# A change to a kernel

A Trainium2 kernel in raw Bass. Each change is traced through the code before it is run; then its result is given, and at the end why.

## The inputs

From the reference program:

~~~python
D_MODEL = 1024
BATCH = 1
SEQ = 256
DEPTH = 1
DEC_BATCH = 1
DEC_SEQ = 64
PAST_LEN = 512
CHUNK = 64
Q_BLOCK = 128
FOX_HD = 64
FOX_HEADS = (D_MODEL // 2) // FOX_HD
FOX_W = FOX_HEADS * FOX_HD
DIFF_HD = 64
DIFF_HEADS = (D_MODEL // 2) // (2 * DIFF_HD)
DIFF_W = DIFF_HEADS * 2 * DIFF_HD
MIX_WIDTH = FOX_W + DIFF_W
OFF_FQ = 0
OFF_FK = OFF_FQ + FOX_W
OFF_FV = OFF_FK + FOX_W
OFF_FF = OFF_FV + FOX_W
OFF_DQ = OFF_FF + FOX_HEADS
OFF_DK = OFF_DQ + DIFF_W
OFF_DV = OFF_DK + DIFF_W
IN_COLS = OFF_DV + DIFF_W
NUM_BUCKETS = 32
MAX_DISTANCE = 128
N_EXPERTS = 32
TOP_K = 4
D_FF = D_MODEL
SWIGLU_LIMIT = 7.0
SWIGLU_ALPHA = 1.702
PLE_DIM = 256
NORM_EPS = 1e-6
SUBLN_EPS = 1e-5
NEG_INF = -1e30
FORGET_BIAS_INIT = 2.0
kernel_name = "fox_diff_hybrid_moe_stream_step"
_drawn_inputs = setup_inputs
def setup_inputs(seed: int = 0) -> dict:
    key = jax.random.key(seed)
    ks = iter(jax.random.split(key, 40))
    f32 = jnp.float32
    def nrm(shape, scale=1.0):
        return jax.random.normal(next(ks), shape, f32) * scale
    inp = {}
    inp["x_prompt"] = nrm((BATCH, SEQ, D_MODEL))
    inp["x_sample"] = nrm((DEC_BATCH, DEC_SEQ, D_MODEL))
    inp["p_prompt"] = nrm((DEPTH, BATCH, SEQ, PLE_DIM))
    inp["p_sample"] = nrm((DEPTH, DEC_BATCH, DEC_SEQ, PLE_DIM))
    inp["cache_fox_k"] = nrm((DEPTH, DEC_BATCH, PAST_LEN, FOX_HEADS, FOX_HD))
    inp["cache_fox_v"] = nrm((DEPTH, DEC_BATCH, PAST_LEN, FOX_HEADS, FOX_HD))
    inp["cache_fox_logf"] = jax.nn.log_sigmoid(FORGET_BIAS_INIT + nrm((DEPTH, DEC_BATCH, PAST_LEN, FOX_HEADS)))
    inp["cache_diff_k"] = nrm((DEPTH, DEC_BATCH, PAST_LEN, DIFF_HEADS, 2, DIFF_HD))
    inp["cache_diff_v"] = nrm((DEPTH, DEC_BATCH, PAST_LEN, DIFF_HEADS, 2 * DIFF_HD))
    inp["g_mix"] = 1.0 + nrm((DEPTH, D_MODEL), 0.02)
    inp["w_in"] = nrm((DEPTH, D_MODEL, IN_COLS), D_MODEL ** -0.5)
    inp["b_forget"] = FORGET_BIAS_INIT + nrm((DEPTH, FOX_HEADS), 0.1)
    inp["diff_lambda"] = nrm((DEPTH, 4, DIFF_HD), 0.1)
    inp["diff_subln_g"] = 1.0 + nrm((DEPTH, 2 * DIFF_HD), 0.02)
    inp["rel_bias_table"] = nrm((NUM_BUCKETS, DIFF_HEADS), 0.1)
    inp["w_o"] = nrm((DEPTH, MIX_WIDTH, D_MODEL), MIX_WIDTH ** -0.5)
    inp["g_ffn"] = 1.0 + nrm((DEPTH, D_MODEL), 0.02)
    inp["w_router"] = nrm((DEPTH, D_MODEL, N_EXPERTS), D_MODEL ** -0.5)
    inp["b_router"] = nrm((DEPTH, N_EXPERTS), 0.01)
    inp["w_gate"] = nrm((DEPTH, N_EXPERTS, D_MODEL, D_FF), D_MODEL ** -0.5)
    inp["b_gate"] = nrm((DEPTH, N_EXPERTS, D_FF), 0.01)
    inp["w_up"] = nrm((DEPTH, N_EXPERTS, D_MODEL, D_FF), D_MODEL ** -0.5)
    inp["b_up"] = nrm((DEPTH, N_EXPERTS, D_FF), 0.01)
    inp["w_down"] = nrm((DEPTH, N_EXPERTS, D_FF, D_MODEL), D_FF ** -0.5)
    inp["b_down"] = nrm((DEPTH, N_EXPERTS, D_MODEL), 0.01)
    inp["g_ple"] = 1.0 + nrm((DEPTH, D_MODEL), 0.02)
    inp["w_ple_gate"] = nrm((DEPTH, D_MODEL, D_MODEL), D_MODEL ** -0.5)
    inp["w_ple_proj"] = nrm((DEPTH, PLE_DIM, D_MODEL), PLE_DIM ** -0.5)
    inp["g_final"] = 1.0 + nrm((D_MODEL,), 0.02)
    return inp
def setup_inputs(seed=0):
    import zlib
    import numpy as np
    out = dict(_drawn_inputs(seed))
    spreads = {}
    factors = {'b_gate': 8.0, 'b_up': 8.0, 'b_down': 8.0, 'g_ple': 44.966, 'g_final': 7.454}
    for name, (base, spread) in spreads.items():
        noise = np.random.default_rng([zlib.crc32(name.encode()), seed]).standard_normal(out[name].shape)
        drawn = base * np.exp(spread * noise) if base else spread * noise
        out[name] = jnp.asarray(drawn.astype(out[name].dtype))
    for name, factor in factors.items():
        out[name] = (out[name] * factor).astype(out[name].dtype)
    return out
~~~

## The kernel

This version passes the check below. Parts that the changes do not touch are left out, as marked.

~~~python
from contextlib import ExitStack
import itertools
import math
import numpy as np
import concourse.bass as bass
from concourse import mybir
F32 = mybir.dt.float32
BF16 = mybir.dt.bfloat16
I32 = mybir.dt.int32
U32 = mybir.dt.uint32
ALU = mybir.AluOpType
ACT = mybir.ActivationFunctionType
AXX = mybir.AxisListType.X
P = 128
D = 1024
DC = D // P
SEQ, DEC, PAST = 256, 64, 512
NTOK = SEQ + DEC
ROWS = [128, 128, 64]
COL = [64, 192, 0]
NT = 3
FH, HD = 8, 64
DH = 4
GW = 512
# ... lines 25 to 30 left out
NE, TOPK = 32, 4
# ... lines 32 to 34 left out
SLOTS = 64
RUNS = NTOK // SLOTS
EXTRA = NTOK * TOPK // (SLOTS + 1) + 1
STATIC = 4
DOUBLES = (6, 18)
ND = len(DOUBLES)
BASE = NE + ND
RIDERS = tuple(d + k + 1 for k, d in enumerate(DOUBLES))
ITEMS = BASE + EXTRA
COLS = ITEMS + 2
FAR = 4096
# ... lines 46 to 52 stand in the diff
SW = 960
BC = [(512, 640), (384, 640), (0, 576)]
BW = 640
# ... lines 56 to 69 left out
def build(nc, A, O):
    ctx = ExitStack()
    with ctx:
        def sb(name, shape, dt=F32):
            return ctx.enter_context(nc.sbuf_tensor(name, shape, dt))
        def sem(name):
            return ctx.enter_context(nc.semaphore(name))
        ps = ctx.enter_context(nc.psum_tensor("ps", [P, 8, 512], F32))
        psf = ps[:, :, :].rearrange("p b n -> p (b n)")
        ring = sb("ring", [P, RING, DC * 512])
        X = sb("X", [P, NT, D])
        H = sb("H", [P, NT, D])
        hT = sb("hT", [P, DC, NTOK])
        area = sb("area", [P, 9216])
# ... lines 84 to 99 left out
        S = ring[:, 1, 0:4 * SW].rearrange("p (b n) -> p b n", b=4)
# ... lines 101 to 105 left out
        def cut(n):
            nonlocal a
            a += n
            return area[:, a - n:a]
        tokT = cut(GW).rearrange("p (c n s) -> p c n s", c=QC, n=2)
        actT = cut(GW).rearrange("p (c n s) -> p c n s", c=QC, n=2)
        tok_rows, gate, sig, up, act, yrow = [cut(GW) for _ in range(6)]
# ... lines 113 to 117 left out
        pick = cut(NT * SLOTS).rearrange("p (t n) -> p t n", t=NT)
        iota_s = cut(SLOTS)
        posm = cut(NT * NE).rearrange("p (t n) -> p t n", t=NT)
# ... lines 121 to 123 left out
        iota_e = cut(NE)
        L = cut(NT * NE).rearrange("p (t n) -> p t n", t=NT)
        masks = cut(TOPK * NT * NE).rearrange("p (k t n) -> p k t n", k=TOPK, t=NT)
        mask = masks[:, TOPK - 1]
        first = cut(COLS)
# ... lines 129 to 137 left out
        tokT_2 = cut(GW).rearrange("p (c n s) -> p c n s", c=QC, n=2)
        score, order, swap = cut(NE), cut(NE), cut(NE)
        here, there = cut(NE), cut(NE)
        two = cut(8)
        moved = cut(4)
# ... lines 143 to 149 stand in the diff
        grow = sb("grow", [24, P])
        gT = sb("gT", [P, 24])
        wff = sb("wff", [P, DC, FH])
# ... lines 153 to 161 left out
        ss = sb("ss", [P, 4, NT])
# ... lines 163 to 171 left out
        topf = sb("topf", [P, NT, 8])
        w4 = sb("w4", [P, NT, TOPK])
# ... lines 174 to 176 left out
        rowi = sb("rowi", [P, 1], U32)
        far = sb("far", [P, 1])
        gE = sb("gE", [P, 2, QC])
        itemtab = sb("itemtab", [1, COLS], I32)
        loadtab = sb("loadtab", [1, COLS], I32)
        two_i = sb("two_i", [P, 8], U32)
        cnti = sb("cnti", [1, 1], I32)
        bvec = ring[0:DH, 2, 3072:3840]
        zvec = ring[0:DH, 1, 0:768]
        squares_of = ring[:, 2, 3072:4096].rearrange("p (t n) -> p t n", t=2)
# ... lines 187 to 200 stand in the diff
        rscr = nc.dram_tensor("rel_by_distance", [DH, P, 769], F32, kind="Internal").ap()
        x_in, g_in, small_in, vc_in, ff_in, tab_in = [sem(n) for n in ("x_in", "g_in", "small_in", "vc_in", "ff_in", "tab_in")]
        kc_in = [sem("kc_in0"), sem("kc_in1")]
        bias_in, bias_part, rel_out, rel_rows, rel_in, out_dma = [sem(n) for n in ("bias_in", "bias_part", "rel_out", "rel_rows", "rel_in", "out_dma")]
        wqk = [sem(f"wqk{i}") for i in range(CHUNK_SLOTS)]
        wv_in, wout_in = sem("wv_in"), sem("wout_in")
        consts = sem("consts")
        logs_out, logs_in = sem("logs_out"), [sem("logs_in0"), sem("logs_in1")]
        dve_seq, act_seq, pool_seq = sem("dve_seq"), sem("act_seq"), sem("pool_seq")
        sumsq, rstd_ok, rows_ok = sem("sumsq"), sem("rstd_ok"), sem("rows_ok")
        gT_ps, gT_sb = sem("gT_ps"), sem("gT_sb")
        hT_ps, hT_sb = sem("hT_ps"), sem("hT_sb")
        kc_ps, kc_sb = sem("kc_ps"), sem("kc_sb")
        ff_ps, zabs, lse, lf_ok = sem("ff_ps"), sem("zabs"), sem("lse"), sem("lf_ok")
        ct_ps, ct_sb = sem("ct_ps"), sem("ct_sb")
        u_ps, u_sb = sem("u_ps"), sem("u_sb")
        kr_ps, kr_sb = sem("kr_ps"), sem("kr_sb")
        s_ps, s_sb, exp_ok, prob_ok = sem("s_ps"), sem("s_sb"), sem("exp_ok"), sem("prob_ok")
        pt_ps, pt_sb, o_ps, o_sb = sem("pt_ps"), sem("pt_sb"), sem("o_ps"), sem("o_sb")
        sub_ss, sub_rstd, mixed_ok = sem("sub_ss"), sem("sub_rstd"), sem("mixed_ok")
        wo_ps, x1_ok = sem("wo_ps"), sem("x1_ok")
        hn_ps, hn_sb = sem("hn_ps"), sem("hn_sb")
        lg_ps, mask_ok, pos_ps, need_ps, top_ok, w_exp = sem("lg_ps"), sem("mask_ok"), sem("pos_ps"), sem("need_ps"), sem("top_ok"), sem("w_exp")
        y_out = sem("y_out")
        items_ok, scatter_turn = sem("items_ok"), sem("scatter_turn")
        wst = [sem(f"wst{i}") for i in range(RING)]
        piece_used = sem("piece_used")
        pick_ok, sel_ok, rows_ps, num_ps, rows_sb, rownum_ok = [sem(n) for n in ("pick_ok", "sel_ok", "rows_ps", "num_ps", "rows_sb", "rownum_ok")]
# ... lines 229 to 234 stand in the diff
        yg = [[sem(f"yg{i}_{k}") for k in range(TOPK)] for i in range(NT)]
        x2_ok, pT_ps, pT_sb, pj_ps, pj_sb, gt_ps, tg_ok, x3_ok = [sem(n) for n in ("x2_ok", "pT_ps", "pT_sb", "pj_ps", "pj_sb", "gt_ps", "tg_ok", "x3_ok")]
        block = ctx.enter_context(nc.Block())
        OFF_D = OFF_FF + FH
        OFF = {(1, "q"): OFF_D, (1, "k"): OFF_D + GW, (1, "v"): OFF_D + 2 * GW, (0, "q"): 0, (0, "k"): GW, (0, "v"): 2 * GW}
# ... lines 240 to 274 left out
        def lin(i, m, a=0):
            reg, c, step = i
            return c * m + a if reg is None else reg * (step * m) + (c * m + a)
        def item(i, d=0):
            return (i[0], i[1] + d, i[2])
        def at(c):
            return (None, c, 1)
# ... lines 282 to 290 stand in the diff
        def down(tile, n):
            return tile[n * SLOTS:(n + 1) * SLOTS, :]
        @block.sync
        def _(sp):
            sp.dma_start(X[:, 0:2, :], A["x_prompt"][0].rearrange("(t p) n -> p t n", p=P)).then_inc(x_in, 16)
            sp.dma_start(X[0:DEC, 2, :], A["x_sample"][0]).then_inc(x_in, 16)
            for x, n in enumerate(("cache_fox_k", "cache_diff_k")):
                sp.dma_start(kcache[x], A[n].rearrange(RE[n], p=P)).then_inc(kc_in[x], 16)
            sp.dma_start(wff[:, :, :], w_in[:, :, OFF_FF:OFF_FF + FH]).then_inc(ff_in, 16)
            sp.dma_start(LC[:, :, :], A["cache_fox_logf"][0, 0].rearrange("(t p) h -> p t h", p=P)).then_inc(ff_in, 16)
# ... lines 301 to 304 left out
            def load_values(x):
                sp.dma_start(wv, w_in[:, :, OFF[x, "v"]:OFF[x, "v"] + GW]).then_inc(wv_in, 16)
# ... lines 307 to 311 left out
            for x, n in enumerate(("cache_fox_v", "cache_diff_v")):
                sp.dma_start(vcache[x], A[n].rearrange(RE[n], p=P)).then_inc(vc_in, 16)
            def load(e, s, slot):
                src = wexp[s // 2][bass.ds(e, 1), s % 2].rearrange("a p c n -> (a p) c n") if not isinstance(e, int) else wexp[s // 2][e, s % 2]
                sp.dma_start(piece4(slot), src).then_inc(wst[slot], 16)
            def load_logs(h):
                if h >= 2:
                    sp.wait_ge(s_sb, 2 * DH + h - 1)
                sp.dma_start(logs[:, h % 2, :], cscr[h:h + 1, :].to_broadcast([P, KEYS])).then_inc(logs_in[h % 2], 16)
            sp.wait_ge(ct_sb, 1)
            sp.dma_start(cscr[:, :], CT).then_inc(logs_out, 16)
# ... lines 323 to 328 stand in the diff
                sp.wait_ge(u_ps, CHUNKS[k - CHUNK_SLOTS] + 1)
                load_chunk(k)
            for h in range(2, FH):
                load_logs(h)
            sp.wait_ge(u_ps, len(PRODUCTS))
            for h in range(2):
                sp.dma_start(wout[h], w_o[:, :, h * GW:(h + 1) * GW]).then_inc(wout_in, 16)
            sp.wait_ge(kr_ps, 8)
# ... lines 337 to 342 stand in the diff
            sp.wait_ge(o_ps, NO)
            for q in (1, 2, 5, 6, 7):
                load(q // PPI, q % PPI, q)
# ... lines 346 to 351 stand in the diff
            sp.wait_ge(items_ok, 1)
            def loaded(i):
                return sp.value_load(loadtab[0:1, bass.ds(lin(i, 1), 1)], min_val=0, max_val=NE - 1)
            def load_all(ld):
                e = loaded(ld)
                for s in range(PPI):
                    sp.wait_ge(piece_used, lin(ld, PPI, s + 1 - RING))
                    load(e, s, slot_of(ld[1] * PPI + s))
# ... lines 360 to 392 stand in the diff
            sp.wait_ge(rows_ok, 3 * NT + 1)
            sp.dma_start(O["y_sample"][0], H[0:DEC, 2, :]).then_inc(y_out, 16)
            sp.wait_ge(y_out, 32)
        @block.gpsimd
        def _(pool):
# ... lines 398 to 408 left out
            tri(ident[:, :], 0, P, ALU.is_equal, 0.0).then_inc(consts, 1)
# ... lines 410 to 430 left out
            ranges, first = t5_ranges()
            for b, lo, hi in ranges:
                lo, hi = lo - first, hi - first + 1
                last = g.tensor_scalar(bvec[:, lo:hi], zvec[:, lo:hi], tabT[:, b:b + 1], None, ALU.add)
# ... lines 435 to 440 stand in the diff
            g.dma_start(relb, skew).then_inc(rel_in, 16)
            pool.wait_ge(lf_ok, 1)
            g.dma_start(O["logf_p"][0, 0].rearrange("(t p) n -> p t n", p=P), LF[:, 0:2, :]).then_inc(out_dma, 16)
            g.dma_start(O["logf_s"][0, 0], LF[0:DEC, 2, :]).then_inc(out_dma, 16)
# ... lines 445 to 448 left out
            for x, nm in ((0, "fv"), (1, "dv")):
                g.dma_start(O[nm + "_p"][0, 0].rearrange("(t p) h -> p t h", p=P), vnew[x][:, 0:2, :]).then_inc(out_dma, 16)
                g.dma_start(O[nm + "_s"][0, 0], vnew[x][0:DEC, 2, :]).then_inc(out_dma, 16)
            pool.wait_ge(kr_sb, 16)
            for x, nm in ((0, "fk"), (1, "dk")):
                g.dma_start(O[nm + "_p"][0, 0].rearrange("(t p) h -> p t h", p=P), krow[x][:, 0:2, :]).then_inc(out_dma, 16)
                g.dma_start(O[nm + "_s"][0, 0], krow[x][0:DEC, 2, :]).then_inc(out_dma, 16)
# ... lines 456 to 466 left out
            for h in range(2):
                ins = g.memset(down(far[:, :], h), float(2 * FAR + h))
            ins.then_inc(consts, 1)
            pool.wait_ge(consts, 3)
            for t in range(NT):
                norm_power(1, t)
# ... lines 473 to 480 stand in the diff
                g.indirect_dma_start(out=yscr[:, :], out_offset=bass.IndirectOffsetOnAxis(ap=rowi[:, 0:1], axis=0),
                                     in_=yrow, in_offset=None, bounds_check=2 * NTOK * TOPK - 1,
                                     oob_is_err=False).then_inc(y_dma, 16)
                pool.wait_ge(y_dma, i * 16 + 16)
# ... lines 485 to 489 left out
        def _(act_e):
            s = nc.scalar
            n = 0
            def link(ins):
# ... lines 494 to 496 left out
                act_e.wait_ge(act_seq, n)
            for i, nm in enumerate(("g_mix", "g_ffn", "g_ple")):
                s.dma_start(grow[8 * i:8 * i + 8, :], A[nm][0].rearrange("(c p) -> c p", p=P)).then_inc(g_in, 16)
            with nc.allow_non_contiguous_dma(reason="128 table entries, transposed"):
# ... lines 501 to 507 stand in the diff
                    s.activation(hT[:, c, :], ps[:, c, 0:NTOK], ACT.Copy, scale=gT[:, 8 * gi + c:8 * gi + c + 1]).then_inc(hT_sb, 1)
            act_e.wait_ge(x_in, 32)
            for t in range(NT):
                squares(0, t)
            s.dma_start(bf[:, :], A["b_forget"].to_broadcast([P, FH])).then_inc(small_in, 16)
            s.dma_start(dlam, A["diff_lambda"].rearrange("a b c -> a (b c)").to_broadcast([P, 4 * HD])).then_inc(small_in, 16)
            s.dma_start(subg[:, :], A["diff_subln_g"].to_broadcast([P, P])).then_inc(small_in, 16)
            s.dma_start(br[:, :], A["b_router"].to_broadcast([P, NE])).then_inc(small_in, 16)
            s.dma_start(gE[:, :, :], A["g_ffn"][0].rearrange("(h p c) -> p h c", h=2, c=QC)).then_inc(small_in, 16)
            s.dma_start(wr[:, :, :], A["w_router"][0].rearrange("(c p) n -> p c n", p=P)).then_inc(small_in, 16)
            act_e.wait_ge(gT_sb, 1)
            evac_T(0, 0)
            act_e.wait_ge(zabs, 1)
            act_e.wait_ge(consts, 2)
            link(s.activation(z[:, 2, :], z[:, 1, :], ACT.Exp, scale=-1.0))
            s.activation(z[:, 3, :], z[:, 2, :], ACT.Ln, bias=ones[:, 0:1]).then_inc(lse, 1)
            def evac_product(i):
                x, kind, m = PRODUCTS[i]
                act_e.wait_ge(u_ps, i + 1)
# ... lines 527 to 591 left out
            for t in range(NT):
                r = ROWS[t]
                act_e.wait_ge(top_ok, t + 1)
                s.activation(w4[0:r, t, :], top[0:r, t, 0:TOPK], ACT.Exp, bias=wsum[0:r, 0, t:t + 1],
                             accum_out=wsum[0:r, 1, t:t + 1]).then_inc(w_exp, 1)
# ... lines 597 to 599 left out
            def gate_sigmoid(i):
                act_e.wait_ge(g_sb, lin(i, 1, 1))
                s.activation(sig, gate, ACT.Sigmoid, scale=ALPHA).then_inc(sig_ok, 1)
            def act_columns(i):
                act_e.wait_ge(actT_ps, lin(i, 1, 1))
                s.activation(actT.rearrange("p c n s -> p (c n s)"), ps[:, ACT_BANK, :], ACT.Copy).then_inc(actT_ok, 1)
            def down_rows(i):
                act_e.wait_ge(yrow_free, lin(i, 1, 1))
                s.activation(yrow, ps[:, Y_BANK, :], ACT.Copy).then_inc(y_sb, 1)
            def trip(i, ld=None):
# ... lines 610 to 612 left out
                act_e.wait_ge(piece_used, lin(ld or i, PPI, 6))
                down_rows(i)
            def double(k):
# ... lines 616 to 619 left out
                act_columns(a)
                token_rows(item(b, 1))
                act_e.wait_ge(lane_ps, 3 * k + 3)
                down_rows(a)
                act_columns(b)
# ... lines 625 to 630 stand in the diff
            n1 = nl + ND
            with act_e.Fori(0, DOUBLES[0] - 1) as j:
                trip((j, 1, 1))
            double(0)
# ... lines 635 to 648 stand in the diff
                for c in range(DC):
                    ins = s.activation(hT[:, c, COL[t]:COL[t] + r], ps[:, 4 + c // 4, (c % 4) * P:(c % 4) * P + r],
                                       ACT.Copy, scale=gT[:, 16 + c:17 + c])
                ins.then_inc(hT_sb, 1)
            evac_tile(0)
            for t in range(NT):
                act_e.wait_ge(x2_ok, t + 1)
                squares(2, t)
            for t in range(NT):
                r = ROWS[t]
                for h in range(2):
                    act_e.wait_ge(gt_ps, 2 * t + h + 1)
                    if t < 2:
                        act_e.wait_ge(rstd_ok, 2 * NT + t + 1)
                    src = ps[0:r, gate_bank(t) + h, :] if t < 2 else down(ps[:, gate_bank(t), :], h)
                    s.activation(tsig[0:r, h * GW:(h + 1) * GW], src, ACT.Sigmoid, scale=ss[0:r, 2, t:t + 1] if t < 2 else 1.0).then_inc(tg_ok, 1)
                    if h == 0 and t + 1 < NT:
                        evac_tile(t + 1)
                act_e.wait_ge(x3_ok, t + 1)
                squares(3, t)
        @block.tensor
        def _(pe):
            T = nc.tensor
            def mm(out, lhsT, rhs, first, last):
                return T.matmul(out, lhsT, rhs, start=first, stop=last)
# ... lines 674 to 884 left out
            def gather(i):
                pe.wait_ge(pick_ok, lin(i, 1, 1))
# ... lines 887 to 896 left out
            def columns_of(rows, b):
                for c in range(QC):
                    last = T.transpose(ps[:, b, c * P:(c + 1) * P], rows[:, c::QC], ident[:, :])
                return last
            def tokens(i):
                pe.wait_ge(rows_sb, lin(i, 1, 1))
                columns_of(tok_rows, TOK_BANK).then_inc(tokT_ps, 1)
            def bias(r, b):
                for n in range(2):
                    mm(down(ps[:, b, :], n), sel, bparts[:, r, n * GW:(n + 1) * GW], True, False)
            def rows_of(ld, s, stat, b):
                w = piece4(slot_in(ld, s))
                for c in range(QC):
                    for n in range(2):
# ... lines 911 to 917 stand in the diff
                    pe.wait_ge(wst[slot_in(ld, s)], 16 * ((c * PPI + s) // RING + 1))
# ... lines 919 to 925 stand in the diff
            def trip(i, ld=None):
                ld = ld or i
                pe.wait_ge(tok_ok, lin(i, 1, 1))
                pe.wait_ge(sel_ok, lin(ld, 1, 1))
                bias(0, G_BANK)
                product(ld, 0, tokT, G_BANK)
                if i is FIRST:
                    tables()
                product(ld, 1, tokT, G_BANK)
# ... lines 935 to 941 stand in the diff
                pe.wait_ge(act_ok, lin(i, 1, 1))
                columns_of(act, ACT_BANK).then_inc(actT_ps, 1)
                tokens(item(i, 1))
                pe.wait_ge(actT_ok, lin(i, 1, 1))
                product(ld, 4, actT, Y_BANK)
                product(ld, 5, actT, Y_BANK)
            def double(k):
                a, b = at(RIDERS[k] - 1), at(RIDERS[k])
                ld = at(DOUBLES[k])
                pe.wait_ge(tok_ok, a[1] + 1)
                pe.wait_ge(sel_ok, ld[1] + 1)
# ... lines 953 to 957 left out
                rows_of(ld, 1, tokT, G_BANK).then_inc(lane_ps, 1)
# ... lines 959 to 961 left out
                pe.wait_ge(tok_ok, b[1] + 1)
# ... lines 963 to 967 left out
                rows_of(ld, 3, tokT, U_BANK).then_inc(lane_ps, 1)
# ... lines 969 to 972 left out
                pe.wait_ge(y_sb, a[1])
                bias(2, Y_BANK)
                pe.wait_ge(act_ok, a[1] + 1)
                columns_of(act, ACT_BANK).then_inc(actT_ps, 1)
                gather(item(b, 1))
                pe.wait_ge(actT_ok, a[1] + 1)
# ... lines 979 to 981 left out
                rows_of(ld, 5, actT, Y_BANK).then_inc(lane_ps, 1)
                pe.wait_ge(act_ok, b[1] + 1)
                columns_of(act, ACT_BANK).then_inc(actT_ps, 1)
                pe.wait_ge(y_sb, a[1] + 1)
                bias(2, Y_BANK)
                tokens(item(b, 1))
# ... lines 988 to 994 stand in the diff
            pe.wait_ge(rows_ok, 2 * NT)
            gather(FIRST)
            pe.wait_ge(need_ok, 1)
            mm(ps[:, TAB_BANK, 100:101], below[:, :], need, True, True)
            mm(ps[0:1, TAB_BANK, 101:102], need, ones[:, 0:1], True, True).then_inc(rank_ps, 1)
# ... lines 1000 to 1003 left out
            nl = pe.value_load(cnti[0:1, 0:1], min_val=NE - 1, max_val=NE + EXTRA - 1)
            n1 = nl + ND
# ... lines 1006 to 1009 left out
            with pe.Fori(2, DOUBLES[1] // GROUP) as j:
                for d in range(GROUP):
                    trip((j, d + 1, GROUP), (j, d, GROUP))
            for c in range(DOUBLES[1] // GROUP * GROUP, DOUBLES[1]):
                trip(at(c + 1), at(c))
            double(1)
            trip(at(DOUBLES[1] + 3), at(DOUBLES[1] + 1))
# ... lines 1017 to 1056 stand in the diff
                r = ROWS[t]
                pe.wait_ge(hT_sb, 2 * DC + t + 1)
                if t == 0:
                    pe.wait_ge(tail_in[0], 32)
# ... lines 1061 to 1074 left out
        def _(dve):
# ... lines 1076 to 1082 left out
            def scaled_rows(k, t):
                r = ROWS[t]
                dve.wait_ge(rstd_ok, NT * k + t + 1)
                return V.tensor_scalar(H[0:r, t, :], X[0:r, t, :], ss[0:r, k, t:t + 1], None, ALU.mult)
# ... lines 1087 to 1127 left out
            def scores(u):
# ... lines 1129 to 1136 left out
                for t in range(NT):
                    r = ROWS[t]
                    src, dst = psf[0:r, o + SC[t][0]:o + SC[t][1]], S[0:r, u % 4, SC[t][0]:SC[t][1]]
# ... lines 1140 to 1160 left out
            def weights(i):
# ... lines 1162 to 1175 left out
                for t in range(NT):
                    r = ROWS[t]
                    c = slice(*SC[t])
                    ins = V.scalar_tensor_tensor(S[0:r, us[0] % 4, c], S[0:r, us[1] % 4, c], cc[0:r, i, t:t + 1], S[0:r, us[0] % 4, c], ALU.mult, ALU.add)
                ins.then_inc(prob_ok, 1)
            for p in range(PAIRS):
                scores(2 * p)
                scores(2 * p + 1)
# ... lines 1184 to 1189 stand in the diff
                        if t == 2:
                            dve.wait_ge(sub_ss, 1)
                        for hh in range(DH):
                            v = H[0:r, t, GW + hh * P:GW + (hh + 1) * P]
                            ins = V.scalar_tensor_tensor(squares_of[0:r, t % 2, hh * P:(hh + 1) * P], v, 1.0, v, ALU.mult, ALU.mult,
                                                         accum_out=ssd[0:r, t, hh:hh + 1])
# ... lines 1196 to 1215 left out
            def add_out(t, h):
                r = ROWS[t]
                dve.wait_ge(wo_ps, 2 * t + h + 1)
                src = ps[0:r, 2 * t + h, :] if t < 2 else down(ps[:, 4, :], h)
# ... lines 1220 to 1290 left out
            def expert_of(i):
                return i[1] if i[0] is None and i[1] < STATIC else dve.value_load(itemtab[0:1, bass.ds(lin(i, 1), 1)], min_val=0, max_val=NE - 1)
            def gate_rows(i, b):
                V.tensor_scalar(gate, ps[:, b, :], LIMIT, None, ALU.min).then_inc(g_sb, 1)
                dve.wait_ge(sig_ok, lin(i, 1, 1))
                V.tensor_tensor(gate, gate, sig, ALU.mult)
            def act_rows(i, b):
                V.tensor_scalar(up, ps[:, b, :], LIMIT, -LIMIT, ALU.min, ALU.max).then_inc(up_sb, 1)
                dve.wait_ge(up_sb, lin(i, 1, 1))
                V.scalar_tensor_tensor(act, up, 1.0, gate, ALU.add, ALU.mult).then_inc(act_ok, 1)
# ... lines 1301 to 1355 left out
            link(V.scalar_tensor_tensor(covered, row_of, two[:, 1:2], covered, ALU.is_equal, ALU.add))
            dve.wait_ge(need_ps, 1)
            link(V.tensor_scalar(need, ps[:, COUNT_BANK, NT * NE:NT * NE + 1], thr, None, ALU.is_gt))
            V.scalar_tensor_tensor(need, covered, 0.0, need, ALU.is_equal, ALU.mult).then_inc(need_ok, 1)
            row_table(FIRST)
            picks(item(FIRST, 1), 1)
            dve.wait_ge(rank_ps, 1)
            link(V.tensor_copy(rank, ps[:, TAB_BANK, 100:101]))
            link(V.tensor_scalar(cnti[0:1, 0:1], ps[0:1, TAB_BANK, 101:102], float(NE - 1), None, ALU.add))
            V.tensor_scalar(pairs, iota_x, rank, need, ALU.is_equal, ALU.mult).then_inc(pair_ok, 1)
            token_columns(FIRST)
            dve.wait_ge(table_ps, 1)
            for k in range(ND):
                exchange(DOUBLES[k], two[:, k:k + 1])
            V.tensor_copy(tabf[0:1, BASE:ITEMS], ps[0:1, TAB_BANK, 128:128 + EXTRA])
# ... lines 1371 to 1392 left out
            nl = dve.value_load(cnti[0:1, 0:1], min_val=NE - 1, max_val=NE + EXTRA - 1)
            n1 = nl + ND
            n0 = n
            with dve.Fori(0, DOUBLES[0] - 1) as j:
                trip((j, 1, 1))
            double(0)
# ... lines 1399 to 1406 stand in the diff
                cnt_tail += 1
                ins.then_inc(dve_seq, 1)
                dve.wait_ge(dve_seq, n0 + cnt_tail)
            def combine(t):
                r = ROWS[t]
                for k in range(TOPK):
                    dve.wait_ge(yg[t][k], 16)
# ... lines 1414 to 1427 stand in the diff
                dve.wait_ge(pj_sb, t + 1)
                for h in range(2):
                    dve.wait_ge(tg_ok, 2 * t + h + 1)
                    c = slice(h * GW, (h + 1) * GW)
# ... lines 1432 to 1455 left out
    arrays, ins, outs = {}, {}, {}
# ... lines 1457 to 1459 left out
        ins[name] = nc.dram_tensor("in_" + name, arr.shape, F32, kind="ExternalInput").ap()
# ... lines 1461 to 1471 left out
~~~

## The check

Each version is built for the chip and then run in the instruction-level simulator with its race detector on. The run must end, and the outputs must be finite and agree with the reference within bounds. A version can fail by a data race, a semaphore race, a deadlock, NaN or inf, wrong values, a read of memory that it has not written, or a refusal by the build. The simulator fills memory that was never written with NaN and refuses most reads of bytes that still belong to an earlier tile.

## Change 1, to the kernel above

~~~diff
--- before.py
+++ after.py
@@ -46,7 +46,7 @@
 RING = 8
 PPI = 6
 GROUP = 4
-LAST = RING - PPI
+LAST = (4, 5, 6, 7, 0, 1)
 QC = 4
 CHUNK_SLOTS = 8
 SC = [(0, 128), (128, 384), (384, 960)]
@@ -143,7 +143,10 @@
         row_of = cut(1)
         covered = cut(1)
         loadf = cut(COLS)
-        assert a <= 9216 and all(d % GROUP == GROUP - 2 for d in DOUBLES)
+        wcol = cut(NT)
+        wpart = cut(TOPK)
+        prow = area[:, 9216 - NT * 256:9216].rearrange("p (t n) -> p t n", t=NT)
+        assert a <= 9216 - NT * 256 and all(d % GROUP == GROUP - 2 for d in DOUBLES)
         ident = sb("ident", [P, P])
         below = sb("below", [P, P])
         ones = sb("ones", [P, P])
@@ -187,14 +190,18 @@
         chunks = ring[:, 3:5, :].rearrange("p b n -> p (b n)")
         wv = piece(0)
         wout = [piece(3), piece(4)]
+        hflat = hT[:, :, :].rearrange("p c n -> p (c n)")
         wple = ring[:, 2:4, :].rearrange("p b n -> p (b n)").rearrange("p (c n) -> p c n", c=DC)
-        wproj = ring[:, 0, 0:2048].rearrange("p (c n) -> p c n", c=2)
-        prow = ring[:, 0, 2048:2816].rearrange("p (t n) -> p t n", t=NT)
-        gfin = ring[:, 0, 2816:3840]
-        ple = ring[:, 1, 0:NT * D].rearrange("p (t n) -> p t n", t=NT)
-        pT = ring[:, 1, 3072:3712].rearrange("p (c n) -> p c n", c=2)
-        tsig = ring[:, 6, 0:1024]
-        Yg = [v.rearrange("p (k n) -> p k n", n=D) for v in (ring[:, 4, :], ring[:, 5, :], area[:, 0:TOPK * D])]
+        wproj = hflat[:, 0:2048].rearrange("p (c n) -> p c n", c=2)
+        pT = [hflat[:, 2048:2048 + NTOK], masks.rearrange("p k t n -> p (k t n)")[:, 0:NTOK]]
+        ple = H[:, :, :]
+        pickT = tok_rows[:, 0:NTOK]
+        gfin = ring[:, 7, 0:D]
+        tsig = ring[:, 7, D:2 * D]
+        junk = ring[:, 7, 2 * D:3 * D]
+        rows2 = ring[:, 7, 3 * D:4 * D]
+        Yg = [ring[:, 4 + t, :].rearrange("p (k n) -> p k n", n=D) for t in range(NT)]
+        zrow = ring[:, 2, 3072:3584]
         yscr = nc.dram_tensor("expert_rows", [NTOK * TOPK * 2, GW], F32, kind="Internal").ap()
         cscr = nc.dram_tensor("running_logs", [FH, KEYS], F32, kind="Internal").ap()
         rvec = nc.dram_tensor("rel_vector", [DH, 768], F32, kind="Internal").ap()
@@ -229,6 +236,8 @@
         tokT_ps, tok_ok, actT_ps, actT_ok = [sem(n) for n in ("tokT_ps", "tok_ok", "actT_ps", "actT_ok")]
         g_sb, sig_ok, up_sb, act_ok = sem("g_sb"), sem("sig_ok"), sem("up_sb"), sem("act_ok")
         lane_ps, tally_ps = sem("lane_ps"), sem("tally_ps")
+        zero_ok, zero_out = sem("zero_ok"), sem("zero_out")
+        pickw_ok, pickT_ps, pickT_sb, ret_ps = sem("pickw_ok"), sem("pickT_ps"), sem("pickT_sb"), sem("ret_ps")
         y_sb, rowi_ok, y_dma, yrow_free = sem("y_sb"), sem("rowi_ok"), sem("y_dma"), sem("yrow_free")
         pair_ok, need_ok, rank_ps, table_ps = sem("pair_ok"), sem("need_ok"), sem("rank_ps"), sem("table_ps")
         tail_in = [sem(f"tail_in{i}") for i in range(4)]
@@ -282,9 +291,9 @@
         def slot_of(q):
             return q % RING
         def gate_bank(t):
-            return (2, 6, 2)[t]
+            return (0, 2, 6)[t]
         def ple_bank(t):
-            return (0, 6, 0)[t]
+            return (3, 6, 3)[t]
         FIRST = at(0)
         G_BANK, U_BANK, Y_BANK, ROWS_BANK, TOK_BANK, ACT_BANK, TAB_BANK, NUM_BANK = range(8)
         POS_BANKS, COUNT_BANK = (5, 5, 3), 4
@@ -323,6 +332,8 @@
             sp.wait_ge(logs_out, 16)
             load_logs(0)
             load_logs(1)
+            sp.wait_ge(zero_ok, 1)
+            sp.dma_start(yscr.rearrange("(p r) n -> p r n", p=P), zrow.unsqueeze(1).to_broadcast([P, NTOK * TOPK * 2 // P, GW])).then_inc(zero_out, 16)
             sp.wait_ge(u_ps, EARLY)
             load_values(0)
             for k in range(CHUNK_SLOTS, len(CHUNKS)):
@@ -337,6 +348,8 @@
             for r, nm in enumerate(("b_gate", "b_up", "b_down")):
                 for k in range(3):
                     sp.dma_start(bias32[k * NE:(k + 1) * NE, r * D:(r + 1) * D], A[nm][0]).then_inc(bias_in, 16)
+            sp.dma_start(prow[:, 0:2, :], A["p_prompt"][0, 0].rearrange("(t p) n -> p t n", p=P)).then_inc(tail_in[2], 16)
+            sp.dma_start(prow[0:DEC, 2, :], A["p_sample"][0, 0]).then_inc(tail_in[2], 16)
             sp.wait_ge(out_dma, OUT_PRE)
             load(0, 0, 0)
             sp.wait_ge(mixed_ok, 1)
@@ -346,6 +359,8 @@
             sp.wait_ge(wo_ps, 2 * NT)
             for q in (3, 4):
                 load(0, q, q)
+            sp.wait_ge(lg_ps, NT)
+            sp.dma_start(wproj, A["w_ple_proj"][0].rearrange("(c p) n -> p c n", p=P)).then_inc(tail_in[1], 16)
             for q in range(RING, GROUP * PPI):
                 sp.wait_ge(piece_used, q - RING + 1)
                 load(q // PPI, q % PPI, slot_of(q))
@@ -360,33 +375,28 @@
             with sp.Fori(1, NE // GROUP - 1) as j:
                 for d in range(GROUP):
                     load_all((j, d, GROUP))
-            for c in range(NE - GROUP, NE - 1):
+            for c in range(NE - GROUP, NE - 2):
                 load_all(at(c))
             nl = sp.value_load(cnti[0:1, 0:1], min_val=NE - 1, max_val=NE + EXTRA - 1)
-            with sp.Fori(NE - 1, nl + 1) as j:
+            with sp.Fori(NE - 2, nl + 1) as j:
                 e = loaded((j, 0, 1))
                 for s in range(PPI):
                     sp.wait_ge(piece_used, lin((j, 0, 1), PPI, s + 1 - PPI))
-                    load(e, s, s + LAST)
-            sp.wait_ge(piece_used, PPI * (NE - 1))
-            sp.dma_start(prow[:, 0:2, :], A["p_prompt"][0, 0].rearrange("(t p) n -> p t n", p=P)).then_inc(tail_in[2], 16)
-            sp.dma_start(prow[0:DEC, 2, :], A["p_sample"][0, 0]).then_inc(tail_in[2], 16)
-            sp.dma_start(wproj, A["w_ple_proj"][0].rearrange("(c p) n -> p c n", p=P)).then_inc(tail_in[1], 16)
-            w_gate_rows = A["w_ple_gate"][0].rearrange("(c p) n -> p c n", p=P)
-            def gate_weights(h):
-                sp.dma_start(wple[:, h * 4:h * 4 + 4, :], w_gate_rows[:, h * 4:h * 4 + 4, :]).then_inc(tail_in[0], 16)
+                    load(e, s, LAST[s])
             def rows_back(t):
                 r = ROWS[t]
                 src = yscr[2 * t * P * TOPK:2 * (t * P + r) * TOPK, :].rearrange("(p k h) n -> p k (h n)", k=TOPK, h=2)
+                sp.wait_ge(piece_used, nl * PPI + (t + 1))
                 for k in range(TOPK):
                     sp.dma_start(Yg[t][0:r, k, :], src[:, k, :]).then_inc(yg[t][k], 16)
-            sp.wait_ge(piece_used, nl * PPI + 2)
-            gate_weights(0)
-            sp.wait_ge(y_dma, nl * 16 + (16 * ND + 16))
+            w_gate_rows = A["w_ple_gate"][0].rearrange("(c p) n -> p c n", p=P)
+            sp.wait_ge(y_dma, nl * 16 + 16 * ND)
             rows_back(0)
-            gate_weights(1)
+            for h in range(2):
+                sp.dma_start(wple[:, h * 4:h * 4 + 4, :], w_gate_rows[:, h * 4:h * 4 + 4, :]).then_inc(tail_in[0], 16)
             for t in range(1, NT):
                 rows_back(t)
+            sp.wait_ge(piece_used, nl * PPI + 4)
             sp.dma_start(gfin, A["g_final"].rearrange("(a n) -> a n", a=1).to_broadcast([P, D])).then_inc(tail_in[3], 16)
             sp.wait_ge(rows_ok, 2 * NT + 3)
             sp.dma_start(O["y_prompt"][0].rearrange("(t p) n -> p t n", p=P), H[:, 0:2, :]).then_inc(y_out, 16)
@@ -435,6 +445,7 @@
             link(last)
             g.dma_start(rvec[:, :], bvec).then_inc(rel_out, 16)
             pool.wait_ge(rel_out, 16)
+            g.memset(zrow, 0.0).then_inc(zero_ok, 1)
             g.dma_start(rscr.rearrange("h p n -> p h n")[:, :, 0:768], rvec.unsqueeze(0).to_broadcast([P, DH, 768])).then_inc(rel_rows, 16)
             pool.wait_ge(rel_rows, 16)
             skew = bass.AP(rscr.tensor, P - 1, [[768, P], [769 * P, DH], [1, BW]])
@@ -473,8 +484,9 @@
             pool.wait_ge(items_ok, 1)
             nl = pool.value_load(cnti[0:1, 0:1], min_val=NE - 1, max_val=NE + EXTRA - 1)
             n1 = nl + ND
+            pool.wait_ge(zero_out, 16)
             pool.sem_inc(yrow_free, 1)
-            with pool.Fori(0, n1 + 1) as i:
+            with pool.Fori(0, n1) as i:
                 pool.wait_ge(rowi_ok, i + 1)
                 pool.wait_ge(y_sb, i + 1)
                 pool.sem_inc(scatter_turn, 1)
@@ -501,7 +513,8 @@
                 s.dma_start(tabT[:, :], A["rel_bias_table"].rearrange("b h -> h b")).then_inc(tab_in, 16)
             def squares(k, t):
                 r = ROWS[t]
-                s.activation(H[0:r, t, :], X[0:r, t, :], ACT.Square, accum_out=ss[0:r, k, t:t + 1]).then_inc(sumsq, 1)
+                out = H[0:r, t, :] if k < 2 else junk[0:r, :]
+                s.activation(out, X[0:r, t, :], ACT.Square, accum_out=ss[0:r, k, t:t + 1]).then_inc(sumsq, 1)
             def evac_T(k, gi):
                 for j, c in enumerate((4, 5, 6, 7, 0, 1, 2, 3)):
                     act_e.wait_ge(hT_ps, DC * k + j + 1)
@@ -625,6 +638,10 @@
                 act_e.wait_ge(piece_used, PPI * DOUBLES[k] + 6)
                 down_rows(b)
             token_rows(FIRST)
+            act_e.wait_ge(pT_ps, 1)
+            act_e.wait_ge(tok_ok, 1)
+            s.activation(pT[0], ps[:, ACT_BANK, 0:NTOK], ACT.Copy)
+            s.activation(pT[1], ps[:, Y_BANK, 0:NTOK], ACT.Copy).then_inc(pT_sb, 1)
             trip(FIRST)
             act_e.wait_ge(items_ok, 1)
             nl = act_e.value_load(cnti[0:1, 0:1], min_val=NE - 1, max_val=NE + EXTRA - 1)
@@ -635,14 +652,26 @@
             with act_e.Fori(DOUBLES[0], DOUBLES[1] - 1) as j:
                 trip((j, 2, 1), (j, 1, 1))
             double(1)
-            with act_e.Fori(DOUBLES[1], nl) as j:
+            with act_e.Fori(DOUBLES[1], nl - 1) as j:
                 trip((j, 3, 1), (j, 1, 1))
-            act_e.wait_ge(pT_ps, 1)
-            s.activation(pT, psf[:, 0:1024].rearrange("p (c n) -> p c n", c=2)[:, :, 0:NTOK], ACT.Copy).then_inc(pT_sb, 1)
-            for t in range(NT):
-                r = ROWS[t]
+            def side_rows(t):
                 act_e.wait_ge(pj_ps, t + 1)
-                s.activation(ple[0:r, t, :], psf[0:r, ple_bank(t) * 512:(ple_bank(t) + 2) * 512], ACT.Copy).then_inc(pj_sb, 1)
+                if t < 2:
+                    ins = s.activation(ple[:, t, :], psf[:, ple_bank(t) * 512:(ple_bank(t) + 2) * 512], ACT.Copy)
+                else:
+                    for h in range(2):
+                        ins = s.activation(ple[0:DEC, t, h * GW:(h + 1) * GW], down(ps[:, ple_bank(t), :], h), ACT.Copy)
+                ins.then_inc(pj_sb, 1)
+            last = (nl, ND, 1)
+            gate_sigmoid(last)
+            act_e.wait_ge(pickT_ps, 1)
+            s.activation(pickT, ps[:, TAB_BANK, 0:NTOK], ACT.Copy).then_inc(pickT_sb, 1)
+            side_rows(0)
+            act_columns(last)
+            side_rows(1)
+            act_e.wait_ge(piece_used, nl * PPI + 6)
+            down_rows(last)
+            side_rows(2)
             def evac_tile(t):
                 r = ROWS[t]
                 act_e.wait_ge(hT_ps, 2 * DC + t + 1)
@@ -911,7 +940,7 @@
                         last = mm(down(ps[:, b, :], n), stat[:, c, s % 2, :], w[:, c, n * GW:(n + 1) * GW], False, s % 2 == 1 and c == QC - 1)
                 return last
             def slot_in(ld, s):
-                return s + LAST if ld[2] == 1 and ld[0] is not None else slot_of(ld[1] * PPI + s)
+                return LAST[s] if ld[2] == 1 and ld[0] is not None else slot_of(ld[1] * PPI + s)
             def wait_piece(ld, s):
                 reg, c, step = ld
                 if reg is None:
@@ -919,7 +948,7 @@
                 elif step == GROUP:
                     pe.wait_ge(wst[slot_in(ld, s)], reg * (16 * GROUP * PPI // RING) + 16 * ((c * PPI + s) // RING + 1))
                 else:
-                    pe.wait_ge(wst[s + LAST], reg * 16 + 16 * (NE * PPI // RING + c + 1 - NE))
+                    pe.wait_ge(wst[LAST[s]], reg * 16 + 16 * (((NE - 2) * PPI + s) // RING + 1 + c - (NE - 2)))
             def product(ld, s, stat, b):
                 wait_piece(ld, s)
                 rows_of(ld, s, stat, b).then_inc(piece_used, 1)
@@ -935,7 +964,9 @@
                 bias(1, U_BANK)
                 product(ld, 2, tokT, U_BANK)
                 product(ld, 3, tokT, U_BANK)
-                if i is not FIRST:
+                if i is FIRST:
+                    pe.wait_ge(pT_sb, 1)
+                else:
                     pe.wait_ge(y_sb, lin(i, 1))
                 bias(2, Y_BANK)
                 gather(item(i, 1))
@@ -988,7 +1019,15 @@
                 pe.wait_ge(actT_ok, b[1] + 1)
                 product(ld, 4, actT, Y_BANK)
                 product(ld, 5, actT, Y_BANK)
+            def side_columns():
+                pe.wait_ge(tail_in[2], 32)
+                for c in range(2):
+                    for t in range(NT):
+                        r = ROWS[t]
+                        last = T.transpose(ps[:, (ACT_BANK, Y_BANK)[c], COL[t]:COL[t] + r], prow[0:r, t, c * P:(c + 1) * P], ident[0:r, 0:r])
+                last.then_inc(pT_ps, 1)
             def tables():
+                side_columns()
                 pe.wait_ge(pair_ok, 1)
                 mm(ps[0:1, TAB_BANK, 128:128 + EXTRA], eid, pairs, True, True)
                 mm(ps[:, TAB_BANK, 160:160 + EXTRA], pair_of, pairs, True, True).then_inc(table_ps, 1)
@@ -1017,40 +1056,65 @@
             with pe.Fori(DOUBLES[1] // GROUP + 1, NE // GROUP - 1) as j:
                 for d in range(GROUP):
                     trip((j, d + 2, GROUP), (j, d, GROUP))
-            for c in range(NE - GROUP, NE - 1):
+            for c in range(NE - GROUP, NE - 2):
                 trip(at(c + 2), at(c))
-            with pe.Fori(NE - 1, nl + 1) as j:
+            with pe.Fori(NE - 2, nl) as j:
                 trip((j, 2, 1), (j, 0, 1))
-            pe.wait_ge(tail_in[2], 32)
-            for c in range(2):
-                for t in range(NT):
-                    r = ROWS[t]
-                    last = T.transpose(ps[:, c, COL[t]:COL[t] + r], prow[0:r, t, c * P:(c + 1) * P], ident[0:r, 0:r])
-            last.then_inc(pT_ps, 1)
-            pe.wait_ge(pT_sb, 1)
-            pe.wait_ge(tail_in[1], 16)
+            def project_ple(t):
+                r = ROWS[t]
+                b = ple_bank(t)
+                for c in range(2):
+                    for h in range(2):
+                        out = ps[0:r, b + h, :] if t < 2 else down(ps[:, b, :], h)
+                        last = mm(out, pT[c][:, COL[t]:COL[t] + r], wproj[:, c, h * GW:(h + 1) * GW], c == 0, c == 1)
+                last.then_inc(pj_ps, 1)
+            def returned(t):
+                r = ROWS[t]
+                for h in range(2):
+                    out = ps[:, (0, 6)[t] + h, :] if t < 2 else down(ps[:, Y_BANK, :], h)
+                    last = mm(out, down(pickT, h)[:, COL[t]:COL[t] + r], down(yrow, h), True, True)
+                last.then_inc(ret_ps, 1)
             def tile_to_T(t):
                 r = ROWS[t]
                 if t < 2:
                     pe.wait_ge(x2_ok, t + 1)
                 else:
                     pe.wait_ge(rows_ok, 2 * NT + 1)
-                rows = X if t < 2 else H
+                rows = X[0:r, t, :] if t < 2 else rows2[0:r, :]
                 for c in range(DC):
-                    last = T.transpose(ps[:, 4 + c // 4, (c % 4) * P:(c % 4) * P + r], rows[0:r, t, c * P:(c + 1) * P], ident[0:r, 0:r])
+                    last = T.transpose(ps[:, 4 + c // 4, (c % 4) * P:(c % 4) * P + r], rows[:, c * P:(c + 1) * P], ident[0:r, 0:r])
                 last.then_inc(hT_ps, 1)
-            def project_ple(t):
-                r = ROWS[t]
-                if t == 2:
-                    pe.wait_ge(pj_sb, 1)
-                for h in range(2):
-                    for c in range(2):
-                        last = mm(ps[0:r, ple_bank(t) + h, :], pT[:, c, COL[t]:COL[t] + r], wproj[:, c, h * GW:(h + 1) * GW], c == 0, c == 1)
-                last.then_inc(pj_ps, 1)
-            pe.wait_ge(y_sb, n1 + 1)
-            pe.wait_ge(rownum_ok, n1 + 2)
-            for t in range(NT):
-                project_ple(t)
+            last_i, last_ld = (nl, ND, 1), (nl, 0, 1)
+            pe.wait_ge(tok_ok, lin(last_i, 1, 1))
+            pe.wait_ge(sel_ok, lin(last_ld, 1, 1))
+            bias(0, G_BANK)
+            product(last_ld, 0, tokT, G_BANK)
+            pe.wait_ge(pickw_ok, 1)
+            for t in range(NT):
+                r = ROWS[t]
+                for n in range(2):
+                    last = mm(down(ps[:, TAB_BANK, COL[t]:COL[t] + r], n), pick[0:r, t, :], ident[0:r, 0:r], True, True)
+            last.then_inc(pickT_ps, 1)
+            product(last_ld, 1, tokT, G_BANK)
+            bias(1, U_BANK)
+            product(last_ld, 2, tokT, U_BANK)
+            pe.wait_ge(tail_in[1], 16)
+            project_ple(0)
+            product(last_ld, 3, tokT, U_BANK)
+            pe.wait_ge(y_sb, lin(last_i, 1))
+            bias(2, Y_BANK)
+            pe.wait_ge(pickT_sb, 1)
+            project_ple(1)
+            pe.wait_ge(act_ok, lin(last_i, 1, 1))
+            columns_of(act, ACT_BANK).then_inc(actT_ps, 1)
+            pe.wait_ge(actT_ok, lin(last_i, 1, 1))
+            product(last_ld, 4, actT, Y_BANK)
+            product(last_ld, 5, actT, Y_BANK)
+            pe.wait_ge(pj_sb, 2)
+            pe.wait_ge(y_sb, lin(last_i, 1, 1))
+            for t in range(NT):
+                returned(t)
+            project_ple(2)
             tile_to_T(0)
             pe.wait_ge(pj_sb, NT)
             for t in range(NT):
@@ -1184,6 +1248,7 @@
                 for o in outs_of(p):
                     weights(o)
                 if p == 5:
+                    dve.wait_ge(zero_out, 16)
                     dve.wait_ge(o_sb, DH)
                     for t in range(NT):
                         r = ROWS[t]
@@ -1399,8 +1464,29 @@
             with dve.Fori(DOUBLES[0], DOUBLES[1] - 1) as j:
                 trip((j, 2, 1), (j, 1, 1))
             double(1)
-            with dve.Fori(DOUBLES[1], nl) as j:
+            with dve.Fori(DOUBLES[1], nl - 1) as j:
                 trip((j, 3, 1), (j, 1, 1))
+            last, last_ld = (nl, ND, 1), (nl, 0, 1)
+            e = expert_of(last)
+            for t in range(NT):
+                r = ROWS[t]
+                V.tensor_scalar(pick[0:r, t, :], iota_s[0:r, :], posm[0:r, t, bass.ds(e, 1)], first[0:r, bass.ds(lin(last, 1), 1)],
+                                ALU.subtract, ALU.is_equal)
+            for t in range(NT):
+                r = ROWS[t]
+                V.scalar_tensor_tensor(wpart[0:r, :], topf[0:r, t, 0:TOPK], iota_e[0:r, bass.ds(e, 1)], w4[0:r, t, :],
+                                       ALU.is_equal, ALU.mult, accum_out=wcol[0:r, t:t + 1])
+            n0 += 1
+            V.memset(wpart[:, :], 0.0).then_inc(dve_seq, 1)
+            dve.wait_ge(dve_seq, n0)
+            for t in range(NT):
+                r = ROWS[t]
+                ins = V.tensor_scalar(pick[0:r, t, :], pick[0:r, t, :], wcol[0:r, t:t + 1], None, ALU.mult)
+            ins.then_inc(pickw_ok, 1)
+            dve.wait_ge(piece_used, lin(last_ld, PPI, 2))
+            gate_rows(last, G_BANK)
+            dve.wait_ge(piece_used, lin(last_ld, PPI, 4))
+            act_rows(last, U_BANK)
             cnt_tail = 0
             def tlink(ins):
                 nonlocal cnt_tail
@@ -1414,14 +1500,26 @@
                     ins = V.scalar_tensor_tensor(X[0:r, t, :], Yg[t][0:r, k, :], w4[0:r, t, k:k + 1], X[0:r, t, :], ALU.mult, ALU.add)
                     if k < TOPK - 1:
                         tlink(ins)
-                ins.then_inc(x2_ok, 1)
+                return ins
+            def add_returned(t):
+                r = ROWS[t]
+                dve.wait_ge(ret_ps, t + 1)
+                for h in range(2):
+                    src = ps[0:r, (0, 6)[t] + h, :] if t < 2 else down(ps[:, Y_BANK, :], h)
+                    ins = V.tensor_tensor(X[0:r, t, h * GW:(h + 1) * GW], src, X[0:r, t, h * GW:(h + 1) * GW], ALU.add)
+                return ins
             def close(t):
                 r = ROWS[t]
                 dve.wait_ge(rstd_ok, 3 * NT + t + 1)
                 V.scalar_tensor_tensor(H[0:r, t, :], X[0:r, t, :], ss[0:r, 3, t:t + 1], gfin[0:r, :], ALU.mult, ALU.mult).then_inc(rows_ok, 1)
-            for t in range(NT):
-                combine(t)
-            scaled_rows(2, 2).then_inc(rows_ok, 1)
+            tlink(combine(0))
+            add_returned(0).then_inc(x2_ok, 1)
+            add_returned(1)
+            tlink(add_returned(2))
+            for t in range(1, NT):
+                combine(t).then_inc(x2_ok, 1)
+            dve.wait_ge(rstd_ok, NT * 2 + 3)
+            V.tensor_scalar(rows2[0:DEC, :], X[0:DEC, 2, :], ss[0:DEC, 2, 2:3], None, ALU.mult).then_inc(rows_ok, 1)
             dve.wait_ge(tail_in[3], 16)
             for t in range(NT):
                 r = ROWS[t]
~~~

### Trace

1. Hunks in order.
- `LAST` becomes a tuple of slots.
- `wcol` and `wpart` are cut; `prow` moves to area columns 8448:9216.
- `wproj`/`pT` move to `hT`/`masks`, `ple` to H, `pickT` to `tok_rows`. `gfin`/`tsig`/`junk`/`rows2` move to ring 7, `Yg` to ring 4, 5, 6. `zrow` is new in ring 2.
- Six semaphores are new; `gate_bank` and `ple_bank` change.
- SP: zero DMA to `yscr`, early `prow` and `wproj`, `LAST` loads from item 30, new tail order.
- Pool: memset of `zrow`, scatter loop one shorter.
- ACT: `junk` output, `pT` copies in the first trip, last trip by hand with `side_rows`.
- PE: `side_columns`, last trip by hand, `returned`.
- DVE: wait on `zero_out`, weighted `pick`, `add_returned`, `rows2`.

2. Do the ring slots agree at item 30? Piece 180 has 180 % 8 = 4, then 5, 6, 7, 0, 1, which is `LAST`. SP at j=30, s=0 waits 180-5=175. Slot 4 last held piece 172, which needs 173. For s=5, slot 1 held 177, needing 178, and the wait is 180. At j=31, s=0 the wait is 181, exactly piece 180 used. At j=nl the form is the same.

3. Do the `wst` targets match? s=0: `((30*6)//8+1)` = 23. Slot 4 received q=4,12,...,172, 22 loads, so the new one is the 23rd. s=4: 184//8+1 = 24; slot 0 had 23 loads through q=176. The term `reg*16` adds one per item. Counts agree, and each slot's loads are separated by `piece_used`.

4. Item indices. PE `Fori(NE - 2, nl)` runs items 32..nl+1, and the last is nl+2=n1. ACT and DVE run `Fori(DOUBLES[1], nl - 1)` with j+3, ending at nl+1. Pool scatters 0..n1-1, so `y_dma` ends at 16*(nl+2), which SP awaits. With nl=31, PE runs one looped trip, item 32, then item 33. The initial and per-scatter increments of `yrow_free` appear to give n1+1, the value `down_rows(last)` needs; the line of the looped increment is left out.

5. The last item's rows are never scattered. What does `rows_back` read? `yscr` has 2560 rows, 20 per partition, and the zero DMA covers all. `pool.wait_ge(zero_out, 16)` puts it before the first scatter. Those rows contribute zero, and `returned` supplies the weighted values instead. So neither NaN nor double counting arises.

6. Is `zrow` safe? It overlays `bvec`; the memset follows `pool.wait_ge(rel_out, 16)`, so the DMA from `bvec` has landed. `squares_of` overlaps it, and DVE waits `zero_out` at p == 5 first. Load q=2 follows `o_ps` at NO, which needs weights of pairs after 5, if there are eight pairs as `FH` plus `2*DH` scores suggest.

7. PSUM in the first trip. `side_columns` writes banks 5 and 2 after `tok_ok` 1. ACT copies 0:320 of each; COL 64, 192, 0 with 128, 128, 64 covers all 320. PE waits `pT_sb` 1 before `bias(2, Y_BANK)`. Does this stall? ACT needs `pT_ps` and `tok_ok` 1, both earlier than that wait. DVE reaches `token_columns(FIRST)` before `table_ps`. No cycle.

8. PSUM in the last trip. `pickT` goes to bank 6, and ACT copies it. `project_ple(0)` uses banks 3 and 4, whose readers finished through `rows_sb` and `tok_ok`. `project_ple(1)` uses 6 and 7 after `pickT_sb`; that semaphore also follows `pickw_ok`, so DVE's previous trip with its bank 7 reads is behind it. `returned(0)` uses 0 and 1 after `act_ok`; `returned(1)` uses 6 and 7 after `pj_sb` 2; `returned(2)` uses bank 2 after `y_sb` n1+1. `project_ple(2)` uses bank 3 after `side_rows(0)`.

9. Two halves in one bank both start with `first_mm`. The Trainium skill's PSUM page says the cleared zone is the bank times the 32-partition quadrants written. Halves at partitions 0 and 64 are disjoint, so c=1 accumulates rightly. The row tiles of `returned(2)` share bank 2 but not a quadrant, and the same page's measured collision is per quadrant.

10. Deadlock in the last trip? PE product 0, then `pickw_ok`, which DVE gives before gate work. Product 1 frees DVE; ACT sigmoid, `pickT`, then `pj_ps` 1. PE issues that after product 2, with `tail_in[1]` loaded long before. Product 3 lets DVE make `act`; ACT copies `actT`, then `side_rows(1)`, already projected. Then piece nl*6+6 and `down_rows`. PE waits `pj_sb` 2 and `y_sb`: both reachable.

11. `pick` is rewritten by DVE while PE might gather. `tok_ok` n1+1 must come from DVE after `tokT_ps` n1+1, hence after `gather(n1)`. The body of DVE `trip` is left out. The rescale of `pick` by `wcol` follows the memset's increment and `dve.wait_ge(dve_seq, n0)`. Both results precede that memset on the same queue, and `n0 += 1` keeps `tlink` consistent. The selection formula cannot be compared, `picks` being left out.

12. `tok_rows` as `pickT`: PE's `tokens(n1)` precedes `pickT_ps`. `ple` in H: `gather(n1)` precedes `pj_ps` 1, and `tile_to_T(2)` now reads `rows2`. `close` rewrites H after DVE used `ple`. `squares` 2 and 3 write `junk`, so H survives.

13. `wproj` lands in `hT` after `lg_ps` NT, when the router has read it. `evac_tile(0)` overwrites it after `hT_ps`, behind `project_ple(2)`. `pT[1]` takes `masks` 0:320, which includes the first 32 columns of `mask`. Its later readers would be in left-out lines; ACT waits `tok_ok` 1 there.

14. Tail. `Yg` 0, 1, 2 wait pieces +1, +2, +3 of slots 4, 5, 6; `gfin` waits +4 for slot 7. `wple` in 2 and 3 follows `y_dma`, after piece 179. `combine(0)` is linked before `add_returned(0)`; `add_returned(2)` is linked before `combine(1)`. `gate_bank(0)` follows `x2_ok` 1 and `gate_bank(1)`'s bank 3 follows `pj_sb` NT. The readers of banks 2 and 6 precede `x2_ok` 2.

15. `prow` in the area's tail is loaded during attention, after `kr_ps` 8. The attention views of `area` are left out, so an overlap is neither shown nor excluded. The assert's total cannot be formed either.

16. Weighing: every printed count, bank and wait closes. The riskiest new access is `returned` into banks 6, 7 and 2, closed by `pe.wait_ge(pj_sb, 2)` and `pe.wait_ge(y_sb, lin(last_i, 1, 1))`. What remains is the early `prow` and the reuse of `masks`, where a race would be first. The forecast is a pass.

Verdict before the run: it passes the check (chance of passing: 73 in 100).

### Result

The version failed with a data race.

~~~text
RaceCondition: Single-core race (core 0)
WRITE(area) without proper synchronization with prior op WRITE(area) which is DVE instruction #816, but this WRITE is only synchronized with DVE instructions through #813.
Prior Instruction I-5777 : DVE TensorScalarPtr out=[dt.float32@area_set+5696:[[9216, 128], [1, 64]]] in=[dt.float32@area_set+5888:[[9216, 128], [1, 64]], dt.float32@area_set:R[DVE_tmp_5782][[9216, 128], [1, 1]], dt.float32@area_set:R[DVE_tmp_5788][[9216, 128], [1, 1]]] op0=AluOpType.subtract reverse0=False op1=AluOpType.is_equal reverse1=False apply_transpose=False is_tensor_scalar_addr=False is_scalar_tensor_tensor=False is_tensor_tensor_scan=False negate_second_output=False 
Current Instruction I-5851 : DVE TensorScalarPtr out=[dt.float32@area_set+5696:[[9216, 128], [1, 64]]] in=[dt.float32@area_set+5888:[[9216, 128], [1, 64]], dt.float32@area_set:R[DVE_tmp_5856][[9216, 128], [1, 1]], dt.float32@area_set:R[DVE_tmp_5862][[9216, 128], [1, 1]]] op0=AluOpType.subtract reverse0=False op1=AluOpType.is_equal reverse1=False apply_transpose=False is_tensor_scalar_addr=False is_scalar_tensor_tensor=False is_tensor_tensor_scan=False negate_second_output=False 
  Fi
~~~

## Why change 1 failed

Another version passed the same check. Against the failing version (the hunks that bear on the fault; 3 others are left out):

~~~diff
--- before.py
+++ after.py
@@ -144,7 +144,7 @@
         covered = cut(1)
         loadf = cut(COLS)
         wcol = cut(NT)
-        wpart = cut(TOPK)
+        wpart = cut(NT * TOPK).rearrange("p (t n) -> p t n", t=NT)
         prow = area[:, 9216 - NT * 256:9216].rearrange("p (t n) -> p t n", t=NT)
         assert a <= 9216 - NT * 256 and all(d % GROUP == GROUP - 2 for d in DOUBLES)
         ident = sb("ident", [P, P])
@@ -198,8 +198,7 @@
         pickT = tok_rows[:, 0:NTOK]
         gfin = ring[:, 7, 0:D]
         tsig = ring[:, 7, D:2 * D]
-        junk = ring[:, 7, 2 * D:3 * D]
-        rows2 = ring[:, 7, 3 * D:4 * D]
+        rows2 = ring[:, 7, 2 * D:3 * D]
         Yg = [ring[:, 4 + t, :].rearrange("p (k n) -> p k n", n=D) for t in range(NT)]
         zrow = ring[:, 2, 3072:3584]
         yscr = nc.dram_tensor("expert_rows", [NTOK * TOPK * 2, GW], F32, kind="Internal").ap()
@@ -513,7 +512,7 @@
                 s.dma_start(tabT[:, :], A["rel_bias_table"].rearrange("b h -> h b")).then_inc(tab_in, 16)
             def squares(k, t):
                 r = ROWS[t]
-                out = H[0:r, t, :] if k < 2 else junk[0:r, :]
+                out = H[0:r, t, :] if k < 2 else Yg[t][0:r, k - 2, :]
                 s.activation(out, X[0:r, t, :], ACT.Square, accum_out=ss[0:r, k, t:t + 1]).then_inc(sumsq, 1)
             def evac_T(k, gi):
                 for j, c in enumerate((4, 5, 6, 7, 0, 1, 2, 3)):
@@ -1468,16 +1469,17 @@
                 trip((j, 3, 1), (j, 1, 1))
             last, last_ld = (nl, ND, 1), (nl, 0, 1)
             e = expert_of(last)
+            dve.wait_ge(pick_ok, lin(last, 1, 2))
             for t in range(NT):
                 r = ROWS[t]
                 V.tensor_scalar(pick[0:r, t, :], iota_s[0:r, :], posm[0:r, t, bass.ds(e, 1)], first[0:r, bass.ds(lin(last, 1), 1)],
                                 ALU.subtract, ALU.is_equal)
             for t in range(NT):
                 r = ROWS[t]
-                V.scalar_tensor_tensor(wpart[0:r, :], topf[0:r, t, 0:TOPK], iota_e[0:r, bass.ds(e, 1)], w4[0:r, t, :],
+                ins = V.scalar_tensor_tensor(wpart[0:r, t, :], topf[0:r, t, 0:TOPK], iota_e[0:r, bass.ds(e, 1)], w4[0:r, t, :],
                                        ALU.is_equal, ALU.mult, accum_out=wcol[0:r, t:t + 1])
             n0 += 1
-            V.memset(wpart[:, :], 0.0).then_inc(dve_seq, 1)
+            ins.then_inc(dve_seq, 1)
             dve.wait_ge(dve_seq, n0)
             for t in range(NT):
                 r = ROWS[t]
~~~

The message names two DVE writes of `pick[0:r, 0, :]`: output offset 5696, with `iota_s` at 5888, one `NT * SLOTS` = 192 further on. The current one is I-5851, in the added block before `gate_rows(last, G_BANK)`. The prior one is I-5777, DVE #816. It is likely the selection ahead at the end of the looped trips, since `picks(item(FIRST, 1), 1)` already runs before the first trip.

Between the looped trips and the added `V.tensor_scalar(pick[0:r, t, :], iota_s[0:r, :], ...)` the printed code has only `e = expert_of(last)`, a register load; the body of `trip` is left out. By the message, no wait before the current write covers #816: DVE is synchronized only through #813. The deciding rule comes from the message: two overlapping writes by DVE need a wait or an explicit drain between them, even though both are on one engine.

The repair is `dve.wait_ge(pick_ok, lin(last, 1, 2))`. Its value is nl + 2 + 2 = n1 + 2, likely the increment of the last selection: one per item 0 to n1 + 1. It orders the pair, so it is a cure.

On a chip, harm is unclear. The VectorE page says that the next op starts after the pipe drains, or earlier if it is not held, but that the drain is no visibility fence. Its stale results are read-after-write; it measures no write-after-write.

The trace in hindsight. Step 11 failed. It asked only whether PE might still gather from `pick`, and never whether DVE's own earlier selection had finished. The printed `picks(item(FIRST, 1), 1)` shows selection running ahead, and no wait stands before the added writes.

Step 11 also closed the rescale with "Both results precede that memset on the same queue". For the rescale's reads that holds, since a wait stands on the later instruction's increment; the passing version likewise waits on one increment, of the last product. But the step did not look at the writes of `wpart`. The three products all wrote one `wpart[0:r, :]`, and `V.memset(wpart[:, :], 0.0)` wrote it again with nothing between. That is the same kind of race, likely the next report (not run). The passing version gives each tile its own `wpart[0:r, t, :]` and puts the increment on the last product.

Step 12 passed `junk` because H survived. Yet `squares(2, t)` wrote one `junk` for every t behind `x2_ok` only, with no wait on ACT's own earlier write: likely another such pair (not run). The passing version writes `Yg[t][0:r, k - 2, :]`.

Step 16 was false in "every printed count, bank and wait closes": the added writes of `pick` had no wait on the earlier selection, and the race did not come at `prow` or `masks`, where the step expected it first.

To carry over. When a loop's last trip is written out by hand on DVE and rewrites a buffer or reuses one scratch tile, look for a wait or an explicit drain that covers DVE's previous write of those bytes, since this checker does not accept DVE's queue order for overlapping writes.
